# A change to a kernel

A Trainium2 kernel in raw Bass. Each change is traced through the code before it is run; then its result is given, and at the end why.

## The inputs

From the reference program:

~~~python
D_MODEL = 1024
BATCH = 1
SEQ = 256
DEPTH = 1
DEC_BATCH = 8
DEC_SEQ = 8
PAST_LEN = 2048
PAGE_SIZE = 128
M_HEADS = 4
M_V = (2 * D_MODEL) // M_HEADS
M_QK = M_V // 2
M_QK_W = M_HEADS * M_QK
M_V_W = M_HEADS * M_V
S_INNER = 2 * D_MODEL
S_HEADDIM = 64
S_HEADS = S_INNER // S_HEADDIM
S_GROUPS = 4
S_HPG = S_HEADS // S_GROUPS
S_STATE = 128
S_CONV_CH = S_INNER + 2 * S_GROUPS * S_STATE
CONV_W = 4
D_FF = 2816
CHUNK = 128
EPS = 1e-6
N_MOD = 9
SPLITS = (M_QK_W, M_QK_W, M_V_W, M_V_W, M_HEADS, M_HEADS, S_INNER, S_CONV_CH, S_HEADS, D_MODEL, D_MODEL)
IN_W = 2 * M_QK_W + 2 * M_V_W + 2 * M_HEADS + S_INNER + S_CONV_CH + S_HEADS + 2 * D_MODEL
kernel_name = 'hybrid_mlstm_ssd_macaron_adaln_step'
~~~

The reference program's inputs, by name, type and shape:

~~~text
x_prompt: float32 [1, 256, 1024]
x_sample: float32 [8, 8, 1024]
c_prompt: float32 [1, 1024]
c_sample: float32 [8, 1024]
state_mlstm_C: float32 [1, 8, 4, 256, 512]
state_mlstm_n: float32 [1, 8, 4, 256]
state_mlstm_m: float32 [1, 8, 4]
state_mlstm_conv: float32 [1, 8, 3, 2048]
state_ssm: float32 [1, 8, 32, 64, 128]
state_ssm_conv: float32 [1, 8, 3, 3072]
ada_w: float32 [1, 1024, 9216]
ada_b: float32 [1, 9216]
norm_ff1: float32 [1, 1024]
ff1_w1: float32 [1, 1024, 2816]
ff1_w3: float32 [1, 1024, 2816]
ff1_w2: float32 [1, 2816, 1024]
norm_mix: float32 [1, 1024]
w_in: float32 [1, 1024, 13352]
m_conv_w: float32 [1, 4, 2048]
m_conv_b: float32 [1, 2048]
m_if_b: float32 [1, 8]
m_head_g: float32 [1, 2048]
w_pa: float32 [1, 2048, 1024]
s_conv_w: float32 [1, 4, 3072]
s_conv_b: float32 [1, 3072]
s_dt_bias: float32 [1, 32]
s_A_log: float32 [1, 32]
s_D: float32 [1, 32]
s_norm_g: float32 [1, 2048]
w_pb: float32 [1, 2048, 1024]
w_out: float32 [1, 1024, 1024]
norm_ff2: float32 [1, 1024]
ff2_w1: float32 [1, 1024, 2816]
ff2_w3: float32 [1, 1024, 2816]
ff2_w2: float32 [1, 2816, 1024]
final_norm: float32 [1024]
~~~

## The kernel

This version passes the check below. Parts that the changes do not touch are left out, as marked.

~~~python
import concourse.bass as bass
from concourse import mybir
from contextlib import ExitStack
FP32 = mybir.dt.float32
F32R = mybir.dt.float32r
ACT = mybir.ActivationFunctionType
ALU = mybir.AluOpType
AX = mybir.AxisListType
D = 1024
TP, SB, ST = 256, 8, 8
TS = SB * ST
T = TP + TS
KD = D // 128
DFF = 2816
KF = DFF // 128
NSEQ = 1 + SB
NMOD = 9
MH, DV, DK = 4, 512, 256
SH, SG, SN = 32, 4, 128
# ... lines 20 to 26 left out
SLOTS = 4
# ... lines 28 to 33 left out
ADA_HEAD = (4, 5, 6, 7, 0, 1, 2, 3)
FRONT = (("ada", 4), ("ada", 5), ("ada", 6), ("ada", 7), ("up1", 0), ("up1", 1), ("ada", 0), ("ada", 1), ("up1", 2), ("ada", 2), ("ada", 3), ("up1", 3))
FRONT_EARLY = 4
# ... lines 37 to 46 stand in the diff
TILES_BEFORE = (0, 8, 16)
ROW_UNITS = (("v", 0), ("v", 1), ("v", 2), ("v", 3), ("mo", 0), ("mo", 1))
HEAD_UNITS = tuple(tuple([("v", 4 * h + 4 + i) for i in range(4)] + [("mo", 2 * h + 2), ("mo", 2 * h + 3)]) for h in range(MH - 1)) + \
    (tuple(("mo", 8 + i) for i in range(8)),)
PA_ORDER = (0, 2, 4, 6, 1, 3, 5, 7) + tuple(range(8, 16))
PART_ORDER = (0, 2, 4, 1, 3, 5) + tuple(range(6, 16))
STEP_SLOTS = (1, 2, 4, 5)
TURN_SLOTS = ({}, {3: 0, 4: 1, 5: 2}, {0: 3, 3: 4, 4: 5, 5: 6}, {0: 7, 3: 8, 4: 9, 5: 10, 6: 11})
EARLY = {name: [(name, 0), (name, 1)] for name in ("qk", "up2")}
CONV_AT = {0: (), 1: (), 2: (0,), 3: (1,), 4: (2,), 5: (3, 4), 6: (5,), 7: (6, 7)}
XBC_FIRST = tuple(range(16, 24)) + tuple(range(4))
# ... lines 58 to 70 stand in the diff
    return ROWS_BEFORE[norm] + LOW_AT[norm][kc]
class Unit:
    def __init__(self, name, q, tiles, parts, kc, split):
        self.name, self.q, self.kc, self.split = name, q, kc, split
        self.own, self.part = divmod(q, parts)
        self.parts, self.opens, self.closes = parts, self.part == 0, self.part == parts - 1
        self.rows = range(self.part * kc, (self.part + 1) * kc)
class Stream:
    SHAPES = {
        "ada": (NMOD * D // 256, 1, KD, 1, False), "up1": (2 * KF, 1, KD, 2, True), "down1": (KD, 2, KF // 2, 1, True),
        "qk": (16, 1, KD, 2, True), "v": (16, 1, KD, 2, True), "mo": (16, 1, KD, 2, True), "pa": (KD, 2, 8, 2, True),
# ... lines 82 to 86 left out
    def __init__(self, order):
        self.units, self.panels, self.split_units, self.at = [], [], [], {}
        panel_at, bank_at = {}, {}
        bank, uses = 3, [0] * 4
        self.left_by, slot_of, panels_in, kept = {}, {}, [[] for _ in range(SLOTS)], False
        for name, q in order:
            tiles, parts, kc, per_panel, split = self.SHAPES[name]
            u = Unit(name, q, tiles, parts, kc, split)
            u.n, u.done = len(self.units), len(self.units) + 1
            u.j, u.new_panel = q % per_panel, q % per_panel == 0
            if u.new_panel:
                panel_at[name, q // per_panel] = len(self.panels)
                self.panels.append([])
            u.panel = panel_at[name, q // per_panel]
            self.panels[u.panel].append(u)
            if u.new_panel:
                if (name, q) == KEPT_FROM:
                    self.kept_slot = min(range(SLOTS), key=lambda s: panels_in[s][-1])
# ... lines 105 to 112 stand in the diff
                    slot_of[u.panel] = slot, 16 * len(panels_in[slot])
                if (name, q) == KEPT_TO:
                    kept = False
            u.slot, u.arrivals = slot_of[u.panel]
            u.width, u.chunks = (256, kc) if parts == 1 else (128, kc * per_panel)
# ... lines 118 to 124 stand in the diff
                bank = (bank + 1) % (2 if name in self.TWO_BANKS or (name, u.own) in self.TWO_OPEN else 4)
                bank_at[name, u.own] = bank, uses[bank]
                uses[bank] += 1
            u.bank, u.uses = bank_at[name, u.own]
            u.freed = u.uses + 1
            u.uses_after = tuple(uses)
            self.at[name, q] = u
            self.units.append(u)
    def of(self, name):
        return [u for u in self.units if u.name == name]
    def range(self, first, last):
        return self.units[self.at[first].n:self.at[last].n + 1]
# ... lines 137 to 147 left out
def unit_order():
    order = list(FRONT)
    for q in range(FRONT_EARLY, 2 * KF):
        order.append(("up1", q))
        order += [("ada", a) for a in ADA_AFTER_UP.get(q, ())]
    for q in range(2 * KD):
        order.append(("down1", q))
        order += [("ada", a) for a in ADA_AFTER_DOWN.get(q, ())]
    order += [("qk", q) for q in range(16)] + list(ROW_UNITS) + [u for head in HEAD_UNITS for u in head]
    order += [("pa", q) for q in PA_ORDER]
    order += [("xbc", q) for q in XBC_FIRST]
    order += [u for phase in PHASE_UNITS for u in phase_order(phase)] + four_each(TAIL_UNITS)
    order += [("pb", q) for q in PART_ORDER]
    order += [("out", q) for q in range(KD)]
    for q in range(2 * KF):
# ... lines 163 to 168 stand in the diff
        self.eng, self.sem, self.n = eng, sem, 0
    def link(self, ins):
# ... lines 171 to 177 left out
def build(nc, io, out):
    st = Stream(unit_order())
    units = st.units
    ctx = ExitStack()
    with ctx:
        def sb(name, shape, dtype=FP32):
            return ctx.enter_context(nc.sbuf_tensor(name, shape, dtype))
        def sem(name):
            return ctx.enter_context(nc.semaphore(name))
# ... lines 187 to 203 left out
        par = sb("par", [128, 336])
        mod = sb("mod", [128, NMOD * KD, NSEQ])
# ... lines 206 to 225 left out
        c_t = sb("c_t", [128, 96])
# ... lines 227 to 265 left out
        def part(off, *shape):
            n = 1
            for s in shape:
                n *= s
            used[0] = max(used[0], off + n)
            assert off + n <= ARENA, off + n
            v = arena[:, off:off + n]
            if len(shape) == 2:
                v = v.rearrange("p (a b) -> p a b", b=shape[1])
            if len(shape) == 3:
                v = v.rearrange("p (a b c) -> p a b c", b=shape[1], c=shape[2])
            return v
# ... lines 278 to 285 left out
        cum_rows = rounded("cum_rows", 14592, 448)
        gate_hi = rounded("gate_hi", 19712, KD * 40)[:, :].rearrange("p (k g) -> p k g", g=40)
# ... lines 288 to 299 stand in the diff
        xg_s = [part(0, KD, TS), part(19200, KD, TS), part(10240, KD, TS)]
        bias_row = part(23552, 256)
        mod_row = [part(23040 + 256 * r, 256) for r in range(2)]
        y_rows = part(0, 3, D)
# ... lines 304 to 346 left out
        banks = [ctx.enter_context(nc.psum_tensor(f"bank{b}", [128, 512], FP32)) for b in range(4)]
        aux4 = ctx.enter_context(nc.psum_tensor("aux4", [128, 4, 512], FP32))
        aux = [aux4[:, b, :] for b in range(4)]
        slot_in = [sem(f"slot_in{s}") for s in range(SLOTS)]
        unit_done = sem("unit_done")
        bank_free = [sem(f"bank_free{b}") for b in range(4)]
        names = """c_in x_in packs_in late_in idents_made front_turned front_read old_sent4 old_sent5 x_turned x_read
            hist_turned hist_read mod_turned mod_read hi_done lo_done sq_ready sumsq_done root_ready inverse_ready u_hi_ready u_lo_ready res_done
# ... lines 355 to 360 left out
            ph_mm ph_copied hmask_ready ht_mm ht_read up_mm up_done yi_mm yi_read yi_tr yi_add gsq_ready gss_done
            grs_ready rr_ready rr_mm gnorm_high gate_open gnorm_done sq_summed xr_ready us_ready yw_ready y_turned y_first y_done y_done_v rowsum_done y_out small_made rows_rooted pad_zero merged act_chain dve_chain pool_chain shift_mm early_put early_made gain_made""".split()
# ... lines 363 to 369 stand in the diff
        tail_sent = [sem(f"tail_sent{h}") for h in range(2)]
        prompt_sent = sem("prompt_sent")
# ... lines 372 to 447 left out
        def four(ap):
            return ap.rearrange("p (t n) -> p t n", n=SN)
        def place(u):
            return u.own if u.name == "qk" else 16 + (u.own + 8) % 24
        def phase_units(gr):
            return [st.at[name, q] for name, q in phase_order(PHASE_UNITS[gr])]
        def tail_units():
# ... lines 455 to 464 stand in the diff
            return w[:, :, u.j * 128:(u.j + 1) * 128] if u.parts == 1 else w[:, u.j * u.kc:(u.j + 1) * u.kc, :]
        def bank_of(u):
            return banks[u.bank][:, 0:T]
# ... lines 468 to 471 left out
        def _(sp_):
            sp_.dma_start(c_rows[0:1, :], io["c_prompt"]).then_inc(S["c_in"], 16)
            sp_.dma_start(c_rows[1:9, :], io["c_sample"]).then_inc(S["c_in"], 16)
            sp_.dma_start(x_rows[:, 0:2, :], io["x_prompt"][0].rearrange("(c p) d -> p c d", p=128)).then_inc(S["x_in"], 16)
            sp_.dma_start(x_rows[0:64, 2, :], io["x_sample"].rearrange("b t d -> (b t) d")).then_inc(S["x_in"], 16)
            def late_parameters():
# ... lines 478 to 489 left out
                with nc.allow_non_contiguous_dma(reason="a few parameter columns"):
                    for dst, src in rows:
                        sp_.dma_start(dst, src).then_inc(S["late_in"], 16)
            def late_packs():
# ... lines 494 to 504 left out
                with nc.allow_non_contiguous_dma(reason="a few parameter columns"):
                    for dst, src in rows:
                        sp_.dma_start(dst, src).then_inc(S["packs_in"], 16)
            def load(u):
                left = st.slot_left_by(u)
                if left is not None and left.split:
                    sp_.wait_ge(S["lo_done"], left.split_no + 1)
                elif left is not None:
                    sp_.wait_ge(unit_done, left.done)
                if left is not None and (left.name, left.q) in (("qk", 1), ("up2", 1)):
                    sp_.wait_ge(S["shift_mm"], shift_at(1 if left.name == "qk" else 2, 1))
                if left is not None and (left.name, left.q) in (("up1", 1), ("up1", 3)):
# ... lines 517 to 522 stand in the diff
                    sp_.wait_ge(S["kt_mm"], 8)
                    sp_.wait_ge(S["qk_mm"], MH)
                    sp_.wait_ge(S["q_ready"], 1)
                for k in (2 * j, 2 * j + 1):
                    n = step_of(h, k)
                    use, r = divmod(n, C_BUFFERS)
                    if use:
                        sp_.wait_ge(old_out[r], old_out_base[r] + 16 * use)
                    elif r == 4:
                        sp_.wait_ge(S["lo_done"], st.kept_left[-1].split_no + 1)
                    sp_.dma_start(cbuf(r), c_of(io["state_mlstm_C"], SAMPLE_ORDER[k], h)).then_inc(old_in[r], 16)
            steps = [(st.at[HEAD_UNITS[h][i]].n, h, j) for h in range(MH) for j, i in enumerate(STEP_SLOTS)]
            def state_loads(n):
                gr, j = divmod(n, 4)
                r = n % 4
                sp_.wait_ge(state_out[r], 16 * old_uses[r] + 32 * gr)
                for s in range(2):
# ... lines 540 to 548 stand in the diff
                    state_loads(n)
                while steps and steps[0][0] + 3 <= u.n:
                    memory_loads(*steps.pop(0)[1:])
                if (u.name, u.q) == ("pa", 4):
                    for r in range(4, C_BUFFERS):
                        sp_.wait_ge(old_out[r], old_out_base[r] + 16 * old_uses[r])
                load(u)
                if (u.name, u.q) == ("qk", 10):
                    sp_.wait_ge(S["xr_ready"], TILES_BEFORE[1] + KD)
                    sp_.wait_ge(S["early_made"], early_at(1, 3))
# ... lines 559 to 564 stand in the diff
            for signal, count, c, half in (("y_done_v", 1, 0, 0), ("y_done", 1, 0, 1), ("y_done_v", 2, 1, 1),
                                           ("y_done", 2, 2, 1), ("y_done_v", 3, 2, 0), ("y_done", 3, 1, 0)):
                sp_.wait_ge(S[signal], count)
                cols = slice(half * 512, (half + 1) * 512)
                if c < 2:
                    sp_.dma_start(out["y_p"][0, c * 128:(c + 1) * 128, cols], y_rows[:, c, cols]).then_inc(S["y_out"], 16)
                else:
                    sp_.dma_start(out["y_s"].rearrange("b t d -> (b t) d")[:, cols], y_rows[0:64, 2, cols]).then_inc(S["y_out"], 16)
            sp_.wait_ge(S["y_out"], 6 * 16)
        @block.gpsimd
        def _(pool):
# ... lines 576 to 612 left out
            def first_samples():
                for pair in range(4):
                    k = slice(2 * pair, 2 * pair + 2)
                    pool.wait_ge(S["gain_made"], pair + 1)
                    nc.gpsimd.tensor_tensor(xg_s[0][:, k, :].rearrange("p k (b t) -> p k b t", t=ST), x_t[:, k, TP:T].rearrange("p k (b t) -> p k b t", t=ST),
                                            gain[:, k, 1:NSEQ].unsqueeze(3).to_broadcast([128, 2, SB, ST]), ALU.mult).then_inc(S["us_ready"], 1)
            def first_shifted():
# ... lines 620 to 623 left out
                for pair in range(4):
                    k = slice(2 * pair, 2 * pair + 2)
                    us = u_t[:, k, TP:T].rearrange("p k (b t) -> p k b t", t=ST)
                    pool.wait_ge(S["mod_read"], panels_read(pair) + 1)
                    nc.gpsimd.tensor_tensor(us, us, mod[:, k, 1:NSEQ].unsqueeze(3).to_broadcast([128, 2, SB, ST]), ALU.add).then_inc(S["us_ready"], 1)
            def gained_samples(n):
                for kc in range(KD):
                    pool.wait_ge(S["res_done"], before_gap(n, kc))
                    nc.gpsimd.tensor_tensor(sequences(xg_s[n][:, kc, :]), sequences(x_t[:, kc, TP:T]),
                                            gain[:, kc, 1:NSEQ].unsqueeze(2).to_broadcast([128, SB, ST]), ALU.mult).then_inc(S["us_ready"], 1)
# ... lines 634 to 640 left out
            def normed_samples(n, shift):
                pool.wait_ge(S["inverse_ready"], inverse_at(n, 0))
                pool.wait_ge(S["u_lo_ready"], gained_at(n, KD - 1))
                ch.link(nc.gpsimd.tensor_tensor(xg_s[n][:, :, :], xg_s[n][:, :, :], rs[:, None, TP:T].to_broadcast([128, KD, TS]), ALU.mult))
                nc.gpsimd.tensor_tensor(u_t[:, :, TP:T].rearrange("p k (b t) -> p k b t", t=ST), xg_s[n][:, :, :].rearrange("p k (b t) -> p k b t", t=ST),
                                        mod[:, shift * KD:(shift + 1) * KD, 1:NSEQ].unsqueeze(3).to_broadcast([128, KD, SB, ST]), ALU.add).then_inc(S["us_ready"], 1)
# ... lines 647 to 784 left out
        def _(pe):
            def turn(dst, src, rows):
                return nc.tensor.transpose(dst, src, ident[0:rows, 0:rows])
            def mm(dst, lhs, rhs, first=True, last=True):
                return nc.tensor.matmul(dst, lhs, rhs, start=first, stop=last)
            def early_high(u, first, end):
                if first == 0 and u.uses:
                    pe.wait_ge(bank_free[u.bank], u.uses)
# ... lines 793 to 796 left out
            def early_low(u, first, end, closes=False):
                for kc in range(first, end):
                    pe.wait_ge(S["u_lo_ready"], gained_at(0, kc))
                    ins = mm(bank_of(u), w_hi[u.split_no % 2][:, kc, :], first_lo[:, kc, :], False, closes and kc == KD - 1)
                if closes:
                    ins.then_inc(unit_done, 1)
            def early_rest(u, first, end, closes=False):
# ... lines 804 to 806 left out
                if closes:
                    ins.then_inc(unit_done, 1)
            def front_shift():
                pe.wait_ge(S["mod_read"], panels_read(len(ADA_HEAD)))
# ... lines 811 to 820 left out
            def dense(u, high=u_hi, low=u_lo, late=None, inner=None, behind=1):
                bank, r = bank_of(u), u.split_no % 2
                if u.opens and u.uses:
                    pe.wait_ge(bank_free[u.bank], u.uses)
                pe.wait_ge(S["hi_done"], u.split_no + 1)
                if late is not None:
# ... lines 827 to 836 left out
                    mm(bank, w_lo[r][:, KD - 1, :], high[:, KD - 1, :], False, True).then_inc(unit_done, 1)
# ... lines 838 to 849 left out
                ins.then_inc(unit_done, 1)
            def ada(u):
                w = panel_dst(u)
                pe.wait_ge(home(u), u.arrivals)
                if u.uses:
                    pe.wait_ge(bank_free[u.bank], u.uses)
                for kc in range(KD):
                    g = kc % 4
                    ins = mm(banks[u.bank][32 * g:32 * g + 32, 0:256], c_t[:, NSEQ * kc:NSEQ * kc + 32], w[:, kc, :], kc < 4, kc >= 4)
                ins.then_inc(unit_done, 1)
            def ada_pair(first, second):
                for u in (first, second):
                    pe.wait_ge(home(u), u.arrivals)
                if second.uses:
                    pe.wait_ge(bank_free[second.bank], second.uses)
                for kc in range(KD):
                    for g in range(4):
                        u = (first, second)[g // 2]
                        ins = mm(banks[u.bank][32 * g:32 * g + 32, 0:128], c_t[:, NSEQ * kc:NSEQ * kc + 32],
# ... lines 869 to 874 stand in the diff
                if n == 2:
                    pe.wait_ge(S["early_made"], early_at(1, 1))
                w, columns = panel_dst(u), mod[:, :, :].rearrange("p q s -> p (q s)")
                for kc in range(KD):
                    g, first = kc % 4, NSEQ * (shift * KD + kc)
# ... lines 880 to 886 left out
            def dense_early(u, n):
                bank, r, high, low = bank_of(u), u.split_no % 2, gained_hi[n], gained_lo[n]
                if u.uses:
                    pe.wait_ge(bank_free[u.bank], u.uses)
# ... lines 891 to 894 left out
                for kc in range(KD - 1):
                    pe.wait_ge(S["u_lo_ready"], gained_at(n, kc))
# ... lines 897 to 907 left out
                pe.wait_ge(S["u_lo_ready"], gained_at(n, kc))
                mm(bank, w_hi[r][:, kc, :], low[:, kc, :], False, True).then_inc(unit_done, 1)
            def normed_units(us, n, inner=None):
                for i, u in enumerate(us):
                    if u.uses:
                        pe.wait_ge(bank_free[u.bank], u.uses)
# ... lines 914 to 923 left out
                for i, u in enumerate(us):
                    for kc in range(KD):
                        pe.wait_ge(S["u_lo_ready"], low_at(n, kc))
                        ins = mm(bank_of(u), w_hi[u.split_no % 2][:, kc, :], u_lo[:, kc, :], False, i == 0 and kc == KD - 1)
                    if i == 0:
                        ins.then_inc(unit_done, 1)
# ... lines 930 to 933 left out
                ins.then_inc(unit_done, 1)
# ... lines 935 to 938 left out
            def mod_columns(u):
                p = ada_place(u.q)
                r = p % 2
# ... lines 942 to 948 stand in the diff
                pe.wait_ge(S["sq_summed"], n + 1 if n < 2 else n + SG + 1)
                mm(aux[0][:, 0:T], ones[:, :], sq[:, 0, :], True, False)
# ... lines 951 to 953 left out
            def turn_x(kc):
                b = aux[kc % 2]
                if kc == 0:
                    pe.wait_ge(S["x_in"], 32)
                elif kc >= 2:
# ... lines 959 to 1006 left out
            def late_transposes(q):
# ... lines 1008 to 1012 left out
                if q == 16:
                    pe.wait_ge(S["hist_read"], 1)
                    for m in range(5):
                        ins = turn(aux[1][:, 96 * m:96 * m + 96], sh_rows[0:96, m * 128:(m + 1) * 128], 96)
                    ins.then_inc(S["hist_turned"], 1)
                if q == 19:
                    pe.wait_ge(S["hist_read"], 2)
                    turn(aux[1][:, 0:96], sh_rows[0:96, 5 * 128:6 * 128], 96)
                    turn(aux[1][:, 96:160], n_rows[0:64, :], 64).then_inc(S["hist_turned"], 1)
                if q == 22:
                    pe.wait_ge(S["hist_read"], 4)
                    pe.wait_ge(S["packs_in"], 11 * 16)
                    turn(aux[1][:, 0:104], pk[0:104, 0, :], 104)
                    turn(aux[1][:, 104:216], pk[0:112, 1, :], 112)
# ... lines 1027 to 1037 stand in the diff
                    pending = panel(u, pending)
                else:
                    if u.q == FRONT_EARLY:
                        normed_units((u, st.at["up1", u.q + 1]), 0, inner=front_shift_columns)
                    elif u.q > FRONT_EARLY + 1:
                        dense(u)
                    late_transposes(u.q)
            for u in st.range(("down1", 0), ("down1", 2 * KD - 1)):
                if u.name == "ada":
                    pending = panel(u, pending)
                else:
                    if u.q == 2 * KD - 1:
                        for v in pending:
                            mod_columns(v)
                        pending = []
# ... lines 1053 to 1075 left out
            for u in st.of("qk"):
# ... lines 1077 to 1085 left out
                if u.q == 4:
                    pe.wait_ge(S["gate_lin"], 1)
                    pe.wait_ge(S["mod_read"], panels_read(ADA_LAST_DOWN + 1))
# ... lines 1089 to 1095 left out
            def turn_v(u):
                r = u.own % 2
                pe.wait_ge(bank_free[u.bank], u.freed)
                if u.own < 4:
                    x = banks[3]
                    if u.own == 0:
                        pe.wait_ge(bank_free[3], st.at["qk", 15].uses_after[3])
# ... lines 1103 to 1438 left out
            def group_roots(gr):
# ... lines 1440 to 1443 left out
                if gr == 2:
                    pe.wait_ge(S["yi_add"], SG)
# ... lines 1446 to 1477 left out
            for u in st.range(("up2", 4), ("up2", 2 * KF - 1)):
                if u.name == "ada":
                    pending = panel(u, pending)
# ... lines 1481 to 1498 left out
            pe.wait_ge(S["sq_summed"], 4 + SG)
# ... lines 1500 to 1508 left out
        def _(act):
# ... lines 1510 to 1513 left out
            def high_ahead(u, last=units[-1]):
                done = sum(1 for v in units[:u.n + 1] if v.split)
                while highs[0] < min(done + AHEAD, len(st.split_units)):
# ... lines 1517 to 1519 left out
                    act.wait_ge(slot_in[v.slot], v.arrivals)
                    if v.split_no >= 2:
                        act.wait_ge(unit_done, st.split_units[v.split_no - 2].done)
                    nc.scalar.activation(w_hi[v.split_no % 2][:, 0:v.kc, :], panel_part(v), ACT.Copy).then_inc(S["hi_done"], 1)
# ... lines 1524 to 1532 stand in the diff
                    return
                act.wait_ge(unit_done, u.done)
                if p >= 2:
                    act.wait_ge(S["mod_turned"], p - 1)
                copy(mod_row[p % 2][:, :], banks[u.bank][:, 0:256]).then_inc(bank_free[u.bank], 1)
# ... lines 1538 to 1543 left out
            def root(n):
                act.wait_ge(S["sumsq_done"], n + 1)
                nc.scalar.activation(rs[:, :], aux[0][:, 0:T], ACT.Sqrt, bias=eps_col[:, 0:1], scale=1.0 / D).then_inc(S["root_ready"], 1)
            def tile_high(n, shift, kc):
                act.wait_ge(S["xr_ready"], TILES_BEFORE[n] + kc + 1)
                nc.scalar.activation(u_hi[:, kc, 0:TP], u_t[:, kc, 0:TP], ACT.Identity, bias=mod[:, shift * KD + kc, 0:1]).then_inc(S["u_hi_ready"], 1)
# ... lines 1550 to 1556 left out
            def first_norm_high(pair):
                act.wait_ge(S["mod_read"], panels_read(pair) + 1)
# ... lines 1559 to 1579 left out
            def gap(n, shift, name):
                us = [st.at[name, q] for q in range(4)]
# ... lines 1582 to 1599 left out
            act.wait_ge(S["c_in"], 32)
            nc.scalar.activation(c_rows[0:9, :], c_rows[0:9, :], ACT.Silu).then_inc(S["front_read"], 1)
            act.wait_ge(S["front_turned"], 1)
            copy(c_t[:, 0:72], aux[1][:, 0:72]).then_inc(S["front_read"], 1)
            act.wait_ge(S["front_turned"], 2)
            copy(par[:, 0:80], aux[2][:, 256:336]).then_inc(S["front_read"], 1)
# ... lines 1606 to 1954 left out
            for gr in range(SG):
                us = phase_units(gr)
# ... lines 1957 to 2006 left out
            for i, u in enumerate(tail_units()):
# ... lines 2008 to 2020 left out
                if i == 4:
                    squares(3)
                    nc.scalar.activation(merged_g[:, 0:4, :], merged_g[:, 0:4, :], ACT.Sigmoid).then_inc(S["gate_open"], 1)
                    for r in range(4):
                        act.wait_ge(state_out[r], 16 * old_uses[r] + 32 * SG)
                    act.wait_ge(prompt_sent, 16 * (MH + SG))
# ... lines 2027 to 2051 left out
            def result(kc):
                if kc >= 2:
                    act.wait_ge(S["y_turned"], kc - 1)
                nc.scalar.activation(xw[:, kc % 2, :], x_t[:, kc, :], ACT.Copy, scale=par[:, 96 + kc:97 + kc]).then_inc(S["yw_ready"], 1)
# ... lines 2056 to 2066 left out
            nc.scalar.activation(rs_t[0:64, 2:3], aux[3][0:64, 2:3], ACT.Sqrt, bias=eps_col[0:64, 0:1], scale=1.0 / D).then_inc(S["root_ready"], 1)
# ... lines 2068 to 2074 left out
        def _(dve):
# ... lines 2076 to 2078 left out
            V.memset(c_t[:, 72:96], 0.0).then_inc(S["small_made"], 1)
# ... lines 2080 to 2084 left out
            def low_ahead(u, last=units[-1]):
                done = sum(1 for v in units[:u.n + 1] if v.split)
                while lows[0] < min(done + AHEAD, len(st.split_units)):
# ... lines 2088 to 2093 left out
                        .then_inc(S["lo_done"], 1)
                    lows[0] += 1
# ... lines 2096 to 2102 stand in the diff
                m = mod[:, 2 * p:2 * p + 2, :]
                ch.link(V.tensor_reduce(m, aux[2 + r][:, 0:256].rearrange("p (j g s) -> p j s g", j=2, g=4)[:, :, 0:NSEQ, :], AX.X, ALU.add))
                V.tensor_tensor(m, m, par[:, 2 * p:2 * p + 2].unsqueeze(2).to_broadcast([128, 2, NSEQ]), ALU.add).then_inc(S["mod_read"], 1)
            def new_gain(scale, norm_col):
                g = par[:, norm_col:norm_col + KD].unsqueeze(2).to_broadcast([128, KD, NSEQ])
                dve.wait_ge(S["mod_read"], panels_read(4 * scale + 4))
# ... lines 2109 to 2117 left out
            def tiles_low(n, shift, first, end):
                for kc in range(first, end):
                    dve.wait_ge(S["xr_ready"], TILES_BEFORE[n] + kc + 1)
                    dve.wait_ge(S["u_hi_ready"], high_at(n, kc))
                    V.scalar_tensor_tensor(out=u_lo[:, kc, 0:TP], in0=u_t[:, kc, 0:TP], scalar=mod[:, shift * KD + kc, 0:1],
                                           in1=u_hi[:, kc, 0:TP].bitcast(FP32), op0=ALU.add, op1=ALU.subtract).then_inc(S["u_lo_ready"], 1)
            def samples_low(n, first, end):
                k = slice(first, end)
                dve.wait_ge(S["u_hi_ready"], high_at(n, first))
                V.tensor_tensor(u_lo[:, k, TP:T], u_t[:, k, TP:T], u_hi[:, k, TP:T].bitcast(FP32), ALU.subtract).then_inc(S["u_lo_ready"], 1)
# ... lines 2128 to 2131 left out
            def up(u):
# ... lines 2133 to 2137 left out
                dve.wait_ge(bank_free[w1.bank], w1.freed)
                if (w1.name, w1.q) in EARLY["up2"]:
                    dve.wait_ge(S["early_put"], early_at(2, 2 + w1.q))
                dve.wait_ge(unit_done, u.done)
                a = one(ff_a, t % 4)
                V.tensor_tensor(a, bank_of(u).unsqueeze(1), a, ALU.mult).then_inc(bank_free[u.bank], 1)
                dve.wait_ge(bank_free[u.bank], u.freed)
                halves(ff_hi, ff_lo, t, a, "h_split")
            def residual(u, count0):
# ... lines 2147 to 2149 left out
                dve.wait_ge(unit_done, u.done)
                x1, x2 = x_t[:, kc, 0:TP], x_t[:, kc, TP:T]
                ch.inc(V.scalar_tensor_tensor(out=x1, in0=banks[b][:, 0:TP], scalar=half_g[:, kc, 0:1], in1=x1, op0=ALU.mult, op1=ALU.add))
                V.tensor_tensor(sequences(res_tmp[:, r, :]), sequences(banks[b][:, TP:T]),
                                half_g[:, kc, 1:NSEQ].unsqueeze(2).to_broadcast([128, SB, ST]), ALU.mult).then_inc(bank_free[b], 1)
                dve.wait_ge(bank_free[b], u.freed)
                V.tensor_tensor(x2, x2, res_tmp[:, r, :], ALU.add).then_inc(S["res_done"], 1)
                dve.wait_ge(S["res_done"], count0 + kc + 1)
            def gained_low(n, kc):
# ... lines 2159 to 2162 left out
                V.tensor_tensor(lo[:, kc, TP:T], xg_s[n][:, kc, :], hi[:, kc, TP:T].bitcast(FP32), ALU.subtract).then_inc(S["u_lo_ready"], 1)
            def new_half_g(gate_mod, factor):
                dve.wait_ge(S["mod_read"], panels_read(4 * gate_mod + 4))
# ... lines 2166 to 2173 left out
            def first_gain(pair):
                mod_add(st.at["ada", 4 + pair])
                k = slice(2 * pair, 2 * pair + 2)
                dve.wait_ge(S["mod_read"], pair + 1)
                g = par[:, 72 + 2 * pair:74 + 2 * pair].unsqueeze(2).to_broadcast([128, 2, NSEQ])
                V.scalar_tensor_tensor(out=gain[:, k, :], in0=mod_of(1)[:, k, :], scalar=1.0, in1=g, op0=ALU.add, op1=ALU.mult).then_inc(S["gain_made"], 1)
            def first_gained_low(pair):
# ... lines 2181 to 2186 left out
                V.tensor_tensor(first_lo[:, k, TP:T], xg_s[0][:, k, :], first_hi[:, k, TP:T].bitcast(FP32), ALU.subtract).then_inc(S["u_lo_ready"], 1)
# ... lines 2188 to 2190 left out
            def first_scaled(u):
                dve.wait_ge(unit_done, u.done)
                V.tensor_tensor(ff_a[:, u.q, :], bank_of(u), rs[:, :], ALU.mult).then_inc(bank_free[u.bank], 1)
# ... lines 2194 to 2212 left out
            dve.wait_ge(S["mod_read"], panels_read(1) + 1)
# ... lines 2214 to 2219 left out
            dve.wait_ge(S["mod_read"], panels_read(3) + 1)
# ... lines 2221 to 2225 left out
            V.tensor_copy(bias_cols[:, :, :], aux[1][:, 256:384].rearrange("p (g s) -> p g s", g=4)[:, :, 0:NSEQ]).then_inc(S["early_made"], 1)
            dve.wait_ge(S["early_made"], 1)
            for u in early:
                dve.wait_ge(bank_free[u.bank], u.freed)
            samples = ff_a[:, :, TP:T].rearrange("p q (b t) -> p q b t", t=ST)
            V.tensor_tensor(samples, samples, bias_cols[:, :, 1:NSEQ].unsqueeze(3).to_broadcast([128, 4, SB, ST]), ALU.add).then_inc(S["early_made"], 1)
            low_ahead(early[3])
            dve.wait_ge(S["early_put"], 2)
            for t in range(2):
                a, b = ff_a[:, t, :], ff_a[:, 2 + t, :]
                ch.inc(V.scalar_tensor_tensor(out=a[:, 0:TP], in0=b[:, 0:TP], scalar=bias_cols[:, 2 + t, 0:1], in1=a[:, 0:TP], op0=ALU.add, op1=ALU.mult))
                ch.link(V.tensor_tensor(a[:, TP:T], b[:, TP:T], a[:, TP:T], ALU.mult))
# ... lines 2238 to 2248 stand in the diff
                    up(u)
                else:
                    pending = panel(u, pending)
# ... lines 2252 to 2260 left out
            for u in st.range(("down1", 0), ("down1", 2 * KD - 1)):
                if u.name == "ada":
                    low_ahead(u, st.at["qk", 0])
                    pending = panel(u, pending)
                    continue
                if u.q == 2 * KD - 1:
                    for v in pending:
                        mod_add(v)
                    pending = []
# ... lines 2270 to 2273 left out
            def early_scaled(n, u):
                dve.wait_ge(unit_done, u.done)
# ... lines 2276 to 2281 left out
                V.tensor_tensor(samples, sequences(x[:, TP:T]), sequences(rs[:, TP:T]), ALU.mult).then_inc(bank_free[u.bank], 1)
                dve.wait_ge(bank_free[u.bank], u.freed)
                V.tensor_tensor(samples, samples, bias_cols[:, u.q, 1:NSEQ].unsqueeze(2).to_broadcast([128, SB, ST]), ALU.add).then_inc(S["early_made"], 1)
            def gap_norm(n, shift, name):
                us = [st.at[name, q] for q in range(4)]
# ... lines 2287 to 2289 left out
                V.tensor_reduce(bias_cols[:, 0:2, :], aux[1][:, 256:512].rearrange("p (j g s) -> p j s g", j=2, g=4)[:, :, 0:NSEQ, :], AX.X, ALU.add).then_inc(S["early_made"], 1)
# ... lines 2291 to 2304 left out
            def conv(u, padded, depth, accs, b_col, w_col, tiles, inner=None):
                own, c = u.own, place(u)
                r = (c - (0 if u.name == "qk" else 16)) % depth
                dve.wait_ge(bank_free[u.bank], u.freed)
# ... lines 2309 to 2792 left out
            for u in st.range(("up2", 0), ("up2", 2 * KF - 1)):
# ... lines 2794 to 2796 left out
                else:
                    pending = panel(u, pending)
# ... lines 2799 to 2834 left out
~~~

## The check

Each version is built for the chip and then run in the instruction-level simulator with its race detector on. The run must end, and the outputs must be finite and agree with the reference within bounds. A version can fail by a data race, a semaphore race, a deadlock, NaN or inf, wrong values, a read of memory that it has not written, or a refusal by the build. The simulator fills memory that was never written with NaN and refuses most reads of bytes that still belong to an earlier tile.

## Change 1, to the kernel above

~~~diff
--- before.py
+++ after.py
@@ -37,10 +37,12 @@
 FRONT_LOADS = (("ada", 4), ("ada", 5), ("ada", 6), ("up1", 0), ("ada", 7), ("up1", 2), ("ada", 0), ("ada", 1), ("ada", 2), ("ada", 3))
 FRONT_HOME = {4: 0, 5: 1, 6: 2, 7: 3, 2: 0, 3: 1}
 BESIDE_EARLY = FRONT_LOADS[5:] + (("up1", 4), ("up1", 6))
-ADA_AFTER_UP = {q: (8 + 2 * i, 9 + 2 * i) for i, q in enumerate((9, 13, 17, 21, 25, 29, 33, 37, 41))}
-ADA_AFTER_DOWN = {3: (26, 27), 7: (28, 29), 11: (30, 31)}
-ADA_AFTER_UP2 = {9: (32, 33), 21: (34, 35)}
+ADA_AFTER_UP = {q: tuple(range(8 + 4 * i, 12 + 4 * i)) for i, q in enumerate((9, 16, 23, 30, 37, 43))}
+ADA_AFTER_DOWN = {}
+ADA_AFTER_UP2 = {15: (32, 33, 34, 35)}
 ADA_LAST_DOWN = 31
+ADA_GROUPS = ((4,), (5,), (6,), (7,), (0, 1), (2, 3)) + tuple(ADA_AFTER_UP.values()) + tuple(ADA_AFTER_DOWN.values()) + tuple(ADA_AFTER_UP2.values())
+FOURS = tuple(g for g in ADA_GROUPS if len(g) == 4)
 HIGH_AT = ((3, 3, 6, 6, 9, 9, 12, 12), (3, 3, 4, 5, 6, 7, 8, 9), (3, 3, 4, 5, 6, 7, 8, 9))
 LOW_AT = ((2, 3, 5, 6, 8, 9, 11, 12), tuple(range(2, 10)), tuple(range(2, 10)))
 ROWS_BEFORE = (4, 24, 41)
@@ -58,13 +60,15 @@
 PHASE_UNITS = ((("xbc", 4), ("ga", 0)), (("xbc", 8), ("z", 0)), (("xbc", 12), ("z", 4)), (("gb", 0), ("z", 8)))
 TAIL_UNITS = (("z", 12), ("ga", 4), ("gb", 4))
 def ada_place(p):
-    if 4 <= p < len(ADA_HEAD):
-        return p - 4
-    return 4 + p // 2 if p < 4 else 2 + p // 2
+    return next(i for i, group in enumerate(ADA_GROUPS) if p in group)
 def panels_read(end):
-    return ada_place(end)
-def second_of_pair(name, q):
-    return name == "ada" and q % 2 == 1 and not 4 <= q < len(ADA_HEAD)
+    return ada_place(end) if end < NMOD * D // 256 else len(ADA_GROUPS)
+def group_of(q):
+    return ADA_GROUPS[ada_place(q)]
+def place_of(q):
+    if q in FRONT_HOME:
+        return FRONT_HOME[q]
+    return q % 4 if len(group_of(q)) == 4 and q % 4 < 2 else None
 def high_at(norm, kc):
     return ROWS_BEFORE[norm] + HIGH_AT[norm][kc]
 def low_at(norm, kc):
@@ -105,8 +109,9 @@
                     self.kept_left, kept = self.panels[panels_in[self.kept_slot][-1]], True
                 held = [slot_of[panel_at["up1", p]][0] for p in range(2) if (name, q) in BESIDE_EARLY and panel_at.get(("up1", p)) in slot_of]
                 slot = min((s for s in range(SLOTS) if not (kept and s == self.kept_slot) and s not in held), key=lambda s: panels_in[s][-1] if panels_in[s] else s - SLOTS)
-                if name == "ada" and q in FRONT_HOME:
-                    self.left_by[u.panel], slot_of[u.panel] = None, (None, 16 if q >= 4 else 32)
+                if name == "ada" and place_of(q) is not None:
+                    self.left_by[u.panel] = None
+                    slot_of[u.panel] = None, 16 * sum(1 for a in range(NMOD * D // 256) if place_of(a) == place_of(q) and ada_place(a) <= ada_place(q))
                 else:
                     self.left_by[u.panel] = panels_in[slot][-1] if panels_in[slot] else None
                     panels_in[slot].append(u.panel)
@@ -118,7 +123,7 @@
             if split:
                 u.split_no = len(self.split_units)
                 self.split_units.append(u)
-            if second_of_pair(name, q):
+            if name == "ada" and q != group_of(q)[0]:
                 u.opens = False
                 bank_at[name, u.own] = bank_at[name, u.own - 1]
             if u.opens:
@@ -163,6 +168,15 @@
         order.append(("up2", q))
         order += [("ada", a) for a in ADA_AFTER_UP2.get(q, ())]
     order += [("down2", q) for q in range(2 * KD)]
+    return order
+def load_order(units):
+    order = [u for u in units if u.new_panel]
+    for four in FOURS:
+        first, second = (next(u for u in order if (u.name, u.q) == ("ada", a)) for a in four[0:2])
+        at = order.index(first)
+        del order[at:at + 2]
+        order.insert(at - 2, first)
+        order.insert(at, second)
     return order
 class Chain:
     def __init__(self, eng, sem):
@@ -288,12 +302,12 @@
         gate_lo = rounded("gate_lo", 20032, KD * 40)[:, :].rearrange("p (k g) -> p k g", g=40)
         sb("arena_kept", [128, ARENA])
         mh_rows = part(0, 512)
-        sh_rows = part(2048, 768)
+        sh_rows = part(20480, 768)
         front_panel = [part(off, 2048) for off in (512, 2560, 12160, 14208)]
         pk = part(4608, 3, 128)
         x_rows = part(5504, 3, D)
         c_rows = part(8576, D)
-        n_rows = part(512, 128)
+        n_rows = part(21248, 128)
         ff_a = part(19200, 4, T)
         sq = part(20480, KD, T)
         u_t = part(20480, KD, T)
@@ -363,7 +377,8 @@
         S = {n: sem(n) for n in names}
         state_in = [sem(f"state_in{h}") for h in range(MH)]
         state_out = [sem(f"state_out{h}") for h in range(MH)]
-        old_in, old_in_base = state_in + [S["c_in"], S["x_in"]], (32, 32, 16, 16, 32, 32)
+        front_uses = [sum(1 for a in range(ADA_LAST_DOWN + 1) if place_of(a) == r) for r in range(4)]
+        old_in, old_in_base = state_in + [S["c_in"], S["x_in"]], tuple(16 * n for n in front_uses) + (32, 32)
         old_out, old_out_base = state_out + [S["old_sent4"], S["old_sent5"]], (0,) * C_BUFFERS
         old_uses = [len(range(r, MH * SB, C_BUFFERS)) for r in range(C_BUFFERS)]
         small_out = sem("small_out")
@@ -455,10 +470,15 @@
             return [st.at[name, q] for name, q in four_each(TAIL_UNITS)]
         gate_no = {u.n: i for i, u in enumerate(u for u in units if u.name in ("ga", "z"))}
         def home(u):
-            return state_in[FRONT_HOME[u.q]] if u.slot is None else slot_in[u.slot]
+            return state_in[place_of(u.q)] if u.slot is None else slot_in[u.slot]
+        def arrived(u):
+            if u.slot is None and u.q > ADA_LAST_DOWN:
+                r = place_of(u.q)
+                return u.arrivals + 16 * old_uses[r] + 32 * SG
+            return u.arrivals
         def panel_dst(u):
             if u.slot is None:
-                return front_panel[FRONT_HOME[u.q]].rearrange("p (k n) -> p k n", n=u.width)
+                return front_panel[place_of(u.q)].rearrange("p (k n) -> p k n", n=u.width)
             return ring[u.slot][:, 0:u.chunks * u.width].rearrange("p (k n) -> p k n", n=u.width)
         def panel_part(u):
             w = panel_dst(u)
@@ -517,6 +537,10 @@
                     sp_.wait_ge(S["shift_mm"], 1)
                 if u.name == "ada" and u.q in (2, 3):
                     sp_.wait_ge(unit_done, st.at["ada", u.q + 2].done)
+                elif u.slot is None and u.q > ADA_LAST_DOWN:
+                    sp_.wait_ge(unit_done, st.at["out", KD - 1].done)
+                elif u.slot is None and u.q >= len(ADA_HEAD):
+                    sp_.wait_ge(unit_done, st.at["ada", u.q - 6 if u.q < len(ADA_HEAD) + 2 else u.q - 4].done)
                 sp_.dma_start(panel_dst(u), panel_source(u)).then_inc(home(u), 16)
             def memory_loads(h, j):
                 if h == 0 and j == 0:
@@ -540,9 +564,7 @@
                     sp_.dma_start(four(state_of(n, s)), h_of(io["state_ssm"], j + 4 * s, gr)).then_inc(state_in[r], 16)
             states_before = {("xbc", 2): (0, 1, 2, 3), ("z", 2): (4, 5), ("z", 4): (6,), ("xbc", 12): (7,), ("z", 6): (8, 9),
                              ("gb", 0): (10,), ("gb", 2): (11,), ("z", 10): (12, 13), ("z", 12): (14,), ("z", 14): (15,)}
-            for u in [st.at[name, q] for name, q in FRONT_LOADS] + units[len(FRONT):]:
-                if not u.new_panel:
-                    continue
+            for u in [st.at[name, q] for name, q in FRONT_LOADS] + load_order(units[len(FRONT):]):
                 if (u.name, u.q) == ("xbc", 2):
                     sp_.wait_ge(unit_done, st.at["pa", 2 * KD - 1].done)
                 for n in states_before.get((u.name, u.q), ()):
@@ -559,6 +581,7 @@
                     for h in range(MH):
                         sp_.dma_start(key_rows[32 * h:32 * h + 8, :], io["state_mlstm_n"][0, :, h, :]).then_inc(S["late_in"], 16)
                 if (u.name, u.q) == ("up1", 8):
+                    sp_.wait_ge(S["u_lo_ready"], low_at(0, KD - 1))
                     late_parameters()
                 if (u.name, u.q) == ("up1", 12):
                     late_packs()
@@ -869,6 +892,16 @@
                                  panel_dst(u)[:, kc, g % 2 * 128:(g % 2 + 1) * 128], kc == 0, kc == KD - 1)
                         if kc == KD - 1 and g % 2:
                             ins.then_inc(unit_done, 1)
+            def ada_four(us):
+                for u in us:
+                    pe.wait_ge(home(u), arrived(u))
+                if u.uses:
+                    pe.wait_ge(bank_free[u.bank], u.uses)
+                for kc in range(KD):
+                    for g, u in enumerate(us):
+                        ins = mm(banks[u.bank][32 * g:32 * g + 32, 0:256], c_t[:, NSEQ * kc:NSEQ * kc + 32], panel_dst(u)[:, kc, :], kc == 0, kc == KD - 1)
+                        if kc == KD - 1:
+                            ins.then_inc(unit_done, 1)
             def shift_rows(n, shift, u):
                 pe.wait_ge(slot_in[u.slot], u.arrivals)
                 pe.wait_ge(S["mod_read"], panels_read(4 * shift + 8))
@@ -942,7 +975,7 @@
                 pe.wait_ge(bank_free[u.bank], u.freed)
                 if p >= 2:
                     pe.wait_ge(S["mod_read"], p - 1)
-                for j in range(1 if second_of_pair(u.name, u.q) else 2):
+                for j in range(1 if len(group_of(u.q)) == 2 else 2):
                     ins = turn(aux[2 + r][:, j * 128:(j + 1) * 128], mod_row[r][:, j * 128:(j + 1) * 128], 128)
                 ins.then_inc(S["mod_turned"], 1)
             def sum_squares_most(n):
@@ -1027,11 +1060,17 @@
                     turn(aux[1][:, 216:336], pk[0:120, 2, :], 120).then_inc(S["hist_turned"], 1)
             pending = []
             def panel(u, pending):
-                if u.q % 2 == 0:
+                group = group_of(u.q)
+                if u.q == group[0]:
                     for v in pending:
                         mod_columns(v)
                     return []
-                ada_pair(st.at["ada", u.q - 1], u)
+                if u.q < group[-1]:
+                    return pending
+                if len(group) == 2:
+                    ada_pair(st.at["ada", group[0]], u)
+                else:
+                    ada_four([st.at["ada", q] for q in group])
                 return [u]
             for u in st.range(("up1", FRONT_EARLY), ("up1", 2 * KF - 1)):
                 if u.name == "ada":
@@ -1524,9 +1563,9 @@
                     highs[0] += 1
             def ada_row(u):
                 p = ada_place(u.q)
-                if not 4 <= u.q < len(ADA_HEAD):
-                    if not second_of_pair(u.name, u.q):
-                        return
+                if u.q < group_of(u.q)[-1]:
+                    return
+                if len(group_of(u.q)) == 2:
                     act.wait_ge(unit_done, u.done)
                     act.wait_ge(S["mod_turned"], p - 1)
                     copy(mod_row[p % 2][:, 0:128], banks[u.bank][:, 0:128]).then_inc(bank_free[u.bank], 1)
@@ -2096,7 +2135,13 @@
             def mod_add(u):
                 p, r = u.q, ada_place(u.q) % 2
                 dve.wait_ge(S["mod_turned"], ada_place(p) + 1)
-                if second_of_pair(u.name, p):
+                if len(group_of(p)) == 4:
+                    V.tensor_tensor(mod[:, 2 * p - 6:2 * p + 2, :].rearrange("p (g j) s -> p j g s", j=2),
+                                    aux[2 + r][:, 0:256].rearrange("p (j g s) -> p j g s", j=2, g=4)[:, :, :, 0:NSEQ],
+                                    par[:, 2 * p - 6:2 * p + 2].rearrange("p (g j) -> p j g", j=2).unsqueeze(3).to_broadcast([128, 2, 4, NSEQ]), ALU.add)\
+                        .then_inc(S["mod_read"], 1)
+                    return
+                if len(group_of(p)) == 2:
                     V.tensor_tensor(mod[:, 2 * p - 2:2 * p + 2, :], aux[2 + r][:, 0:128].rearrange("p (g s) -> p g s", g=4)[:, :, 0:NSEQ],
                                     par[:, 2 * p - 2:2 * p + 2].unsqueeze(2).to_broadcast([128, 4, NSEQ]), ALU.add).then_inc(S["mod_read"], 1)
                     return
@@ -2238,11 +2283,11 @@
                 halves(ff_hi, ff_lo, t, one(ff_a, t), "h_split")
             pending = []
             def panel(u, pending):
-                if u.q % 2 == 0:
+                if u.q == group_of(u.q)[0]:
                     for v in pending:
                         mod_add(v)
                     return []
-                return [u]
+                return [u] if u.q == group_of(u.q)[-1] else pending
             for u in st.range(("up1", FRONT_EARLY), ("up1", 2 * KF - 1)):
                 low_ahead(u)
                 if u.name != "ada":
~~~

### Trace

1. Hunks in order.
 - Schedule tables: gated panels 8 to 35 now run in groups of four; `ADA_GROUPS` and `FOURS` are new.
 - `ada_place`, `panels_read`, `group_of`, `place_of`: indices become group numbers, and places 0 and 1 are reused.
 - Stream: panels with a place leave the ring; `arrivals` is counted per place; one PSUM bank per group.
 - `load_order`: the first two panels of a four are loaded earlier.
 - Arena: `sh_rows` moves 2048→20480 and `n_rows` 512→21248.
 - `old_in_base` comes from `front_uses`; `home`, `arrived` and `panel_dst` follow `place_of`.
 - SP: waits for reused places, and a `u_lo_ready` wait before `late_parameters`.
 - PE: `ada_four`, `mod_columns`, `panel`. ACT: `ada_row`. DVE: `mod_add`, `panel`.

2. Groups. (4),(5),(6),(7),(0,1),(2,3) are 0 to 5. The six up1 fours 8-11 … 28-31 are 6 to 11, and 32-35 is 12. `panels_read(8)`=6, `panels_read(12)`=7, `panels_read(32)`=12, and `panels_read(36)`=13 through the new else. Each value counts every group before `end`. `panels_read(pair)+1` gives 5, 5, 6, 6 for pairs 0 to 3, the same as the removed `4 + p // 2` plus one.

3. Arrivals. Place 0 holds 4, 2, 8, 12, 16, 20, 24, 28, then 32. Their counts are 16, 32, 48, …, 128, 144. Place 1 is alike. `front_uses` is 8, 8, 1, 1, so the base is (128,128,16,16,32,32). For 32, `arrived` adds `16 * old_uses[r] + 32 * SG`. The memory loads add 16 per use. The state loads add two DMAs of 16 for each of four n with n % 4 = r, which is 32·4. The sum matches. The state consumers' own waits on `state_in` are left out.

4. Can two DMAs on one `state_in` be in flight at once? Panel 12 waits for `unit_done` of ada 8, and PE issued ada 8 only after `wait_ge(home(u), arrived(u))`. Panels 8 and 9 wait for ada 2 and 3 (q-6), and 2 and 3 wait for 4 and 5. Each panel's increment is consumed before the next panel's is issued. This also protects the panel bytes: unit 8's increment sits on its kc=7 matmul, the last reader of that place.

5. Load order, first trip. The list begins up1 4, up1 6, up1 8, 8, 9, 10, 11. With `at`=3, two entries are deleted, 8 goes to index 1 and 9 to index 3: up1 4, 8, up1 6, 9, up1 8, 10, 11. Middle trip (group after q=16): 12 goes before up1 14 and 13 before up1 16. Last trip: 32 goes before up1's counterpart up2 12 and 33 before up2 14. Ring panels keep their relative order, so slot arrival counts stay valid.

6. Could SP block a panel that PE needs to release it? The load of 12 waits for ada 8, executed after up1 9 and needing 10 and 11, which are already loaded. The load of 16 (before up1 20) waits for the group after up1 16; 14, 15 and up1 16 are loaded by then. The load of 8 waits for ada 2, which precedes up1 3 in PE order. Up1 6 is delayed by that, but `high_ahead` waits for split unit v-2 to finish, so ACT comes to up1 6 only after up1 3, and with it ada 2, is done. No cycle appears.

7. The wait before `late_parameters`: `low_at(0,7)`=4+12=16. Its inputs are the front panels and early units, all issued earlier on SP. Up1 8 is itself loaded before the wait. It can be met.

8. Does 16 clear arena columns 20480 to 21376 of `u_t`? DVE's low counts per pair are one sample step and two tiles; the twelfth is the last. Each waits for `u_hi_ready`, whose last count is also 16, so ACT's reads are behind it, and the Pool writes to `us` come before those reads. The 16 increments each follow their own completion. `ff_a` ends at 20480 and `mod_row` starts at 23040, so neither overlaps. The rows are read by PE transposes at q=16 and q=19. The next `sq` writer follows down1 residuals, whose matmuls come after those transposes; the Trainium skill's TensorE page says matmuls complete in program order.

9. Who else uses 512 to 4608 while 8 to 31 occupy it? The printed views near it are `mh_rows` 0-512, `xg_s[0]` 0-512, `y_rows` 0-3072, `pk` from 4608 and `x_rows` from 5504. The old occupants `sh_rows` and `n_rows` have moved out. All fours of this stretch end before down1. For 32 and 33 the SP wait is on `st.at["out", KD - 1].done`; `y_rows` (0-3072) is written only after up2. Other views at lines 304 to 346 are left out.

10. `ada_four`. Four outputs lie at partitions 32g of one bank, columns 0:256. `c_t[:, 9kc:9kc+32]` reaches 95 of 96 at kc=7. `start` at kc=0 clears each quadrant separately; the Trainium skill's PSUM page gives clearing per bank and written quadrant. So the four open groups do not destroy each other. All are full-K, so only column tiles differ, and these may share a bank. The four `unit_done` increments come in g order, equal to unit order.

11. Bank accounting. For q not first in its group, `bank_at[q] = bank_at[q-1]`, so `uses` counts once. ACT copies 128×256 after the last unit and increments `bank_free` once. `mod_columns` then waits for `freed`. All 128 rows are written, since each lhs has 32 columns.

12. Double buffers. At group 7, ACT waits for `mod_turned` ≥ 6, so group 5 is turned; PE turns group 6 at the start of group 7. `mod_columns` waits for `mod_read` ≥ p-1, so group p-2 has left `aux[2+r]`. `panel` returns `pending`, empty in the middle units, and `[u]` at the last. Group 28-31 stays pending into down1 and is flushed at q=15 on both PE and DVE.

13. `mod_add`. With p=11, the output is columns 16 to 23. Aux column j·128+32g+s is panel 8+g, half j, sequence s. The `mod` index 16+2g+j is matched by `"p (g j) s -> p j g s"`, and `par` is permuted alike. A reduction over g is rightly absent, since each row block now holds the whole K sum. The operands have three free dims; `samples` with `bias_cols` broadcast to `[128, 4, SB, ST]` is already such a DVE operand. There is one PSUM input, and the output is in SBUF.

14. Are the modulations ready in time? 8-11 are added after up1 16 (formerly 17), 16-19 after 30 (formerly 33), 24-27 after 43 (formerly in down1), and 28-31 at down1 15 as before. 32-35 are computed earlier than the old second pair. Nothing slips later. Groups after even q (16, 30) fall inside an up1 panel; banks and `uses` are recomputed by Stream, and `late_transposes(16)` uses `aux[1]`, not the turn banks.

15. Weighing. No failing line was found. The riskiest new access is the DMA of 32 and 33 into 512 to 4608 beside views that are partly left out; its closing line is the wait on the last `out` unit. Next is `sh_rows` inside `u_t`, closed by `low_at(0, KD - 1)`. If something were to fail, a race on those arena bytes would come first. The forecast is a pass.

Verdict before the run: it passes the check (chance of passing: 77 in 100).

### Result

The version deadlocked.

~~~text
DeadlockException: Deadlock detected!
simulate(): machine quiescent with 48 timeline(s) still parked — deadlock:
  core 0 I-11448: parked on SemWait { wait: SyncWait { sync_type: semaphore, id: 100, ant_name: Some("slot_in0"), wait_mode: sem_ge_imm, wait_value: Some(160), wait_reg: None }, receive_overhead_ns: 4 }
  core 0 I-13900: parked on SemWait { wait: SyncWait { sync_type: semaphore, id: 124, ant_name: Some("hi_done"), wait_mode: sem_ge_imm, wait_value: Some(47), wait_reg: None }, receive_overhead_ns: 7 }
  core 0 I-183: parked on SemWait { wait: SyncWait { sync_type: semaphore, id: 104, ant_name: Some("unit_done"), wait_mode: sem_ge_imm, wait_value: Some(75), wait_reg: None }, receive_overhead_ns: 0 }
  core 0 I-3162: parked on SemWait { wait: SyncWait { sync_type: semaphore, id: 124, ant_name: Some("hi_done"), wait_mode: sem_ge_imm, wait_value: Some(47), wait_reg: None }, receive_overhead_ns: 29 }
[cut]
~~~

## Trying a fix

I-183 is parked on `unit_done` ≥ 75; two waiters need `hi_done` ≥ 47 and I-11448 needs `slot_in0` ≥ 160. The message is cut. Counting `unit_order`, up1 43 is done at 72, ada 28 to 31 at 73 to 76. The change's key 43 in `ADA_AFTER_UP` puts that four after `("up1", 2 * KF - 1)`, where PE's and DVE's up1 ranges end; their down1 ranges begin at `("down1", 0)`. Neither loop visits it. PE goes on through down1 0 and 1, giving 74, then needs split unit 46, down1 2: `hi_done` 47. SP, likely reloading ada 30's slot, waits for 75; ACT likely waits for that load. The four must lie inside a range. Key 42 does this for every engine at once and keeps the load order. The up2 key 15 is inside.

~~~diff
--- before.py
+++ after.py
@@ -38,5 +38,5 @@
 FRONT_HOME = {4: 0, 5: 1, 6: 2, 7: 3, 2: 0, 3: 1}
 BESIDE_EARLY = FRONT_LOADS[5:] + (("up1", 4), ("up1", 6))
-ADA_AFTER_UP = {q: tuple(range(8 + 4 * i, 12 + 4 * i)) for i, q in enumerate((9, 16, 23, 30, 37, 43))}
+ADA_AFTER_UP = {q: tuple(range(8 + 4 * i, 12 + 4 * i)) for i, q in enumerate((9, 16, 23, 30, 37, 42))}
 ADA_AFTER_DOWN = {}
 ADA_AFTER_UP2 = {15: (32, 33, 34, 35)}
~~~

With 42 the four lies before up1 43, so PE and DVE visit it, and the pending 31 passes to the flush at down1 15. New panels keep their order, since up1 42 opens the last up1 panel, so `load_order` and slot counts stay. Splitting the pair 42 and 43 repeats 16 and 30, which the run passed. The risk is what the deadlock hid: panels 32 to 35, the `state_in` totals and left-out arena views. A pass is likelier. Chance of passing: 74 in 100.

The patched version passed the check.

The run confirms the cure: with key 42 the four is executed, no further fault appears, and the counts for panels 32 to 35 hold. It was not run on a chip. No order is added and no part of the change is lost; the last group only comes one up1 unit earlier. The slot and the ACT wait were guessed from left-out lines, and "for every engine at once" rests for ACT on left-out loops.

## Why change 1 failed

`range` returns `self.units[self.at[first].n:self.at[last].n + 1]`, so a loop runs only what lies between its two named ends. A group placed after the last unit of one range and before the first of the next belongs to neither, though `Stream` still numbers it and SP still loads it. Before the change the last up1 key was 41, inside the range. A chip would also hang: the missing increments do not exist in the program.

The trace in hindsight. Step 12 went wrong: "Group 28-31 stays pending into down1 and is flushed at q=15 on both PE and DVE." It assumed that some loop visits the group. Counted from 0, the up1 range stops at unit 71 and the down1 range starts at 76; `pending` never receives ada 31. Numbering the boundary would have shown the gap. In the patched version the statement holds.

Step 9's "All fours of this stretch end before down1" and step 14's "28-31 at down1 15 as before" rest on the same assumption. Step 14's "24-27 after 43" is false too: PE and DVE flush that group when `panel` meets ada 28, which it never does, so ada 27 would stay pending until down1 15, and "Nothing slips later" falls with it. That sentence is false with key 42 too, since step 14 compares the fours with their later pairs alone. Panels 8 and 9 were added after up1 13 and are now added after up1 16; 28 and 29 were added after down1 11 and are now added at down1 15, so "as before" fits only 30 and 31. The patched version passed with these slips.

Step 6 followed three groups and found no cycle, but did not follow the last one, where SP waits for a unit that PE never runs. Step 15 named arena races as the likeliest failure; the patched version passed with those views unchanged.

To carry over. When a schedule table moves work to after the last unit of a phase, number the units at the boundary and check that the slices the engine loops walk still include it, since the loader and the done counts cover every unit.
